# A change to a kernel

A Trainium2 kernel in Tile for eight cores. Each change is traced through the code before it is run; then its result is given, and at the end why.

## The inputs

From the reference program:

~~~python
D_MODEL = 2048
BATCH = 1
SEQ = 1024
DEPTH = 1
D_MIX = D_MODEL
D_ATTN = D_MIX // 2
D_POOL = D_MIX - D_ATTN
HEAD_DIM = 128
N_HEADS = D_ATTN // HEAD_DIM
ROPE_DIM = HEAD_DIM // 4
ROPE_THETA = 500000.0
DILATED_PATTERNS = ((128, 1), (512, 4), (2048, 16))
POOL_WINDOWS = (2, 4, 8, 16)
N_POOL_GROUPS = len(POOL_WINDOWS)
POOL_GROUP_DIM = D_POOL // N_POOL_GROUPS
D_IN = 3 * D_ATTN + D_POOL + D_MIX
LN_EPS = 1e-5
DEEPNORM_ALPHA = (2.0 * DEPTH) ** 0.25
DEEPNORM_BETA = (8.0 * DEPTH) ** -0.25
kernel_name = "hybrid_dilated_attn_pool_deepnorm"
_drawn_inputs = setup_float32
def setup_float32(seed: int = 0) -> dict:
    key = jax.random.key(0)
    ks = jax.random.split(key, 8)
    x = jax.random.normal(ks[0], (BATCH, SEQ, D_MODEL), jnp.float32)
    w_in = jax.random.normal(ks[1], (DEPTH, D_MODEL, D_IN), jnp.float32) * D_MODEL ** -0.5
    w_pool = jax.random.normal(ks[2], (DEPTH, N_POOL_GROUPS, POOL_GROUP_DIM, POOL_GROUP_DIM), jnp.float32) * POOL_GROUP_DIM ** -0.5
    pool_scale = 1.0 + 0.02 * jax.random.normal(ks[3], (DEPTH, D_POOL), jnp.float32)
    w_out = jax.random.normal(ks[4], (DEPTH, D_MIX, D_MODEL), jnp.float32) * (D_MIX ** -0.5) * DEEPNORM_BETA
    ln_gain = 1.0 + 0.02 * jax.random.normal(ks[5], (DEPTH, D_MODEL), jnp.float32)
    ln_bias = 0.02 * jax.random.normal(ks[6], (DEPTH, D_MODEL), jnp.float32)
    return {"x": x, "w_in": w_in, "w_pool": w_pool, "pool_scale": pool_scale,
            "w_out": w_out, "ln_gain": ln_gain, "ln_bias": ln_bias}
def setup_float32(seed=0):
    import zlib
    import numpy as np
    out = dict(_drawn_inputs(seed))
    spreads = {}
    factors = {}
    for name, (base, spread) in spreads.items():
        noise = np.random.default_rng([zlib.crc32(name.encode()), seed]).standard_normal(out[name].shape)
        drawn = base * np.exp(spread * noise) if base else spread * noise
        out[name] = __import__('jax').numpy.asarray(drawn.astype(out[name].dtype))
    for name, factor in factors.items():
        out[name] = (out[name] * factor).astype(out[name].dtype)
    return out
def setup_inputs():
    return {k: jnp.asarray(v).astype(jnp.bfloat16) for k, v in setup_float32(0).items()}
~~~

## The kernel

This version passes the check below.

~~~python
from contextlib import ExitStack
import ml_dtypes
import numpy as np
import concourse.bass as bass
from concourse import mybir
ALL = ("core_a", "core_b", "hbm")
G8 = [list(range(8))]
F32 = mybir.dt.float32
BF16 = mybir.dt.bfloat16
ACTF = mybir.ActivationFunctionType
ALU = mybir.AluOpType
S, D, HD = 1024, 2048, 128
ALPHA = 2.0 ** 0.25
EPS = 1e-5
SCALE = HD ** -0.5
NEG = -1.0e30
def input_shard_spec():
    return {
        "w_out": (None, None, ALL),
        "w_pool": (None, ("core_a", "core_b"), None, "hbm"),
        "pool_scale": (None, ALL),
        "ln_gain": (None, ALL),
        "ln_bias": (None, ALL),
    }
def _tables():
    pos = np.arange(S, dtype=np.float64)
    inv = 500000.0 ** (-(2.0 * np.arange(16, dtype=np.float64)) / 32)
    ang = (pos[None, :].astype(np.float32) * inv[:, None].astype(np.float32)).astype(np.float64)
    cos = np.concatenate([np.cos(ang)] * 2, 0)
    sin = np.concatenate([-np.sin(ang), np.sin(ang)], 0)
    rope = np.stack([cos, sin], 1).astype(np.float32)
    q = np.arange(128)[:, None]
    k = np.arange(S)[None, :] - (S - 128)
    d = q - k
    mult = (d >= 0) * ((d <= 128) * 1 + ((d % 4 == 0) & (d <= 512)) * 1 + (d % 16 == 0) * 1)
    with np.errstate(divide="ignore"):
        bias = np.where(mult > 0, np.log(np.maximum(mult, 1)) / SCALE, NEG).astype(np.float32)
    coef = np.zeros((8, 128, 20), np.float32)
    for c in range(8):
        w = (2, 4, 8, 16)[c // 2]
        for j in range(4):
            coef[c, :, j] = 1.0 if w >= 2 ** (j + 1) else 0.0
        coef[c, :, 4:20] = 1.0 / np.minimum(np.arange(16) + 1, w)
    return rope, bias, coef
def kernel(tc, ins, outs):
    nc = tc.nc
    x, w_in, w_out = ins["x"], ins["w_in"], ins["w_out"]
    out = outs[0]
    rope_np, bias_np, coef_np = _tables()
    rope_d = nc.inline_tensor(rope_np, name="rope_tab")
    bias_d = nc.inline_tensor(bias_np, name="bias_tab")
    coef_d = nc.inline_tensor(coef_np, name="coef_tab")
    id_d = nc.inline_tensor(np.eye(128).astype(ml_dtypes.bfloat16), name="ident_tab")
    pid = nc.sync.partition_id()
    CH = [(i * 256, 256) for i in range(4)]
    with ExitStack() as es:
        cp = es.enter_context(tc.sbuf_pool(name="c", bufs=1))
        wp = es.enter_context(tc.sbuf_pool(name="w", bufs=2))
        pp = es.enter_context(tc.psum_pool(name="p", bufs=1))
        es1 = es.enter_context(ExitStack())
        p1 = es1.enter_context(tc.sbuf_pool(name="ph1", bufs=1))
        ident = cp.tile([128, 128], BF16, name="ident")
        w_sb = [p1.tile([128, 768], BF16, name=f"w{k}") for k in range(16)]
        xr = {}
        xT = [[p1.tile([128, 4, 512], BF16, name=f"xT{ch}_{kg}") for kg in range(4)] for ch in range(2)]
        def load_x(ch, kg):
            t = p1.tile([128, 4, 512], BF16, name="xr", bufs=5)
            xr[ch, kg] = t
            nc.sync.dma_start(out=t[:], in_=x[0, ch * 512:(ch + 1) * 512, kg * 512:(kg + 1) * 512].rearrange("(t p) d -> p t d", p=128))
        def load_w(k):
            src = w_in[0, k * 128:(k + 1) * 128, :].rearrange("p (j c) -> p j c", j=6)
            nc.sync.dma_start(out=w_sb[k][:].rearrange("p (j c) -> p j c", j=6), in_=src[:, :, bass.ds(pid * 128, 128)])
        load_x(0, 0)
        nc.scalar.dma_start(out=ident[:], in_=id_d[:, :])
        for kg in range(4):
            if kg:
                load_x(0, kg)
            for k in range(4):
                load_w(kg * 4 + k)
        rope = cp.tile([32, 2, S], F32, name="rope")
        nc.sync.dma_start(out=rope[:], in_=rope_d[:, :, :])
        coef = cp.tile([128, 20], F32, name="coef")
        nc.sync.dma_start(out=coef[:], in_=coef_d[bass.ds(pid, 1), :, :].rearrange("o p c -> p (o c)"))
        wpool = cp.tile([128, 2, 128], BF16, name="wpool")
        nc.sync.dma_start(out=wpool[:], in_=ins["w_pool"][0, 0].rearrange("(t p) e -> p t e", p=128))
        psc = cp.tile([128, 1], BF16, name="psc")
        nc.sync.dma_start(out=psc[:], in_=ins["pool_scale"][0, :].rearrange("(p o) -> p o", o=1))
        bias = cp.tile([128, S], F32, name="bias")
        nc.sync.dma_start(out=bias[:], in_=bias_d[:, :])
        for kg in range(4):
            load_x(1, kg)
        wo = cp.tile([128, 16, 256], BF16, name="wo")
        nc.sync.dma_start(out=wo[:], in_=w_out[0].rearrange("(k p) d -> p k d", p=128))
        xres = cp.tile([128, 8, 256], BF16, name="xres")
        nc.sync.dma_start(out=xres[:], in_=x[0].rearrange("(t p) d -> p t d", p=128)[:, :, bass.ds(pid * 256, 256)])
        lng_b = cp.tile([128, 256], BF16, name="lng_b")
        lnb_b = cp.tile([128, 256], BF16, name="lnb_b")
        nc.sync.dma_start(out=lng_b[:], in_=ins["ln_gain"][0:1, :].broadcast_to([128, 256]))
        nc.sync.dma_start(out=lnb_b[:], in_=ins["ln_bias"][0:1, :].broadcast_to([128, 256]))
        qT = [cp.tile([128, 512], BF16, name=f"qT{c}") for c in range(2)]
        kT = [cp.tile([128, 512], BF16, name=f"kT{c}") for c in range(2)]
        V = [cp.tile([128, 4, 128], BF16, name=f"V{c}") for c in range(2)]
        sga = [cp.tile([128, 512], F32, name=f"sga{c}") for c in range(2)]
        sgp = [cp.tile([128, 512], F32, name=f"sgp{c}") for c in range(2)]
        ub = cp.tile([128, 16 + S], F32, name="ub")
        yc = [cp.tile([128, 2, n], BF16, name=f"yc{i}") for i, (_, n) in enumerate(CH)]
        yall = [cp.tile([128, 8, 2, n], BF16, name=f"yall{i}") for i, (_, n) in enumerate(CH[:2])]
        pl = [cp.tile([128, 512], BF16, name=f"pl{c}") for c in range(2)]
        plall = [cp.tile([128, 8, 512], BF16, name=f"plall{c}") for c in range(2)]
        st = [cp.tile([128, n // 128, 6], F32, name=f"st{i}") for i, (_, n) in enumerate(CH)]
        stall = [cp.tile([128, 8, n // 128, 6], F32, name=f"stall{i}") for i, (_, n) in enumerate(CH)]
        oc = [cp.tile([128, n // 128, 256], BF16, name=f"oc{i}") for i, (_, n) in enumerate(CH)]
        psc2 = cp.tile([128, 1], F32, name="psc2")
        nc.vector.tensor_scalar_mul(psc2[:], psc[:], 0.5)
        lng = cp.tile([128, 256], F32, name="lng")
        lnb = cp.tile([128, 256], F32, name="lnb")
        nc.gpsimd.tensor_copy(lng[:], lng_b[:])
        nc.gpsimd.tensor_copy(lnb[:], lnb_b[:])
        nc.gpsimd.memset(ub[:, 0:16], 0.0)
        mhalf = cp.tile([128, 1], F32, name="mhalf")
        nc.gpsimd.memset(mhalf[:], -0.5)
        pidv = nc.vector.partition_id()
        SHUF = [(i + 16) % 32 for i in range(32)]
        def bank(b, shape, dt=F32, name=None):
            return pp.tile(shape, dt, tag=f"b{b}", name=name or f"ps{b}")
        evac_n = [0]
        def transposes(ch, kg):
            for h in range(2):
                t = bank(6 + h, [128, 2, 512], BF16, name="tp")
                for kk in range(2):
                    for s in range(4):
                        nc.tensor.transpose(t[:, kk, s * 128:(s + 1) * 128], xr[ch, kg][:, s, (2 * h + kk) * 128:(2 * h + kk + 1) * 128], ident[:])
                dst = xT[ch][kg][:, 2 * h:2 * h + 2, :]
                if evac_n[0] % 2 == 0:
                    nc.vector.tensor_copy(dst, t[:])
                else:
                    nc.scalar.copy(dst, t[:])
                evac_n[0] += 1
        def proj(ch, j, k, ps):
            xk = xT[ch][k // 4][:, k % 4, :]
            if j == 2:
                for s in range(4):
                    nc.tensor.matmul(ps[:, s * 128:(s + 1) * 128], lhsT=xk[:, s * 128:(s + 1) * 128],
                                     rhs=w_sb[k][:, 256:384], start=(k == 0 and s == 0), stop=(k == 15),
                                     skip_group_check=True)
            else:
                nc.tensor.matmul(ps[:], lhsT=w_sb[k][:, j * 128:(j + 1) * 128], rhs=xk, start=(k == 0), stop=(k == 15))
        def evac(ch, j, ps):
            c0 = ch * 512
            if j in (0, 1):
                dst = (qT, kT)[j][ch]
                nc.scalar.copy(dst[:], ps[:])
                sh = wp.tile([32, 512], F32, name="sh", bufs=1)
                nc.vector.stream_shuffle(sh[:], ps[0:32, :], SHUF)
                a = wp.tile([32, 512], F32, name="ra", bufs=1)
                nc.vector.tensor_mul(a[:], ps[0:32, :], rope[:, 0, c0:c0 + 512])
                b = wp.tile([32, 512], F32, name="rb", bufs=1)
                nc.vector.tensor_mul(b[:], sh[:], rope[:, 1, c0:c0 + 512])
                nc.vector.tensor_add(dst[0:32, :], a[:], b[:])
            elif j == 2:
                nc.vector.tensor_copy(V[ch][:].rearrange("p t d -> p (t d)"), ps[:])
            elif j == 3:
                nc.scalar.copy(ub[:, 16 + c0:16 + c0 + 512], ps[:])
            else:
                dst = (sga, sgp)[j - 4][ch]
                th = wp.tile([128, 512], F32, name="th", bufs=1)
                nc.scalar.activation(th[:], ps[:], ACTF.Tanh, scale=0.5)
                nc.vector.scalar_tensor_tensor(dst[:], th[:], 1.0, ps[:], op0=ALU.add, op1=ALU.mult)
        def pool_sums(ch):
            c0 = ch * 512
            prev, off, lo = ub, 16 + c0, 15
            for j in range(4):
                sft = 1 << j
                need = (14, 12, 8, 0)[j]
                n = 512 + need
                t = wp.tile([128, 528], F32, name=f"pt{j % 2}", bufs=1)
                a = prev[:, off - need:off + 512] if j == 0 else prev[:, lo - need:lo + 512]
                b = prev[:, off - need - sft:off + 512 - sft] if j == 0 else prev[:, lo - need - sft:lo + 512 - sft]
                nc.vector.scalar_tensor_tensor(t[:, 0:n], b, coef[:, j:j + 1], a, op0=ALU.mult, op1=ALU.add)
                prev, lo = t, need
            u = ub[:, 16 + c0:16 + c0 + 512]
            if ch == 0:
                nc.vector.tensor_mul(prev[:, 0:16], prev[:, 0:16], coef[:, 4:20])
                nc.vector.tensor_scalar_mul(prev[:, 16:512], prev[:, 16:512], coef[:, 19:20])
                nc.vector.tensor_sub(pl[ch][:], prev[:, 0:512], u)
            else:
                nc.vector.scalar_tensor_tensor(pl[ch][:], prev[:, 0:512], coef[:, 19:20], u, op0=ALU.mult, op1=ALU.subtract)
        def pool_mm(ch):
            sel = wp.tile([128, 2, 512], BF16, name="plsel", bufs=1)
            nc.vector.tensor_copy(sel[:], plall[ch][:, bass.ds((pidv // 2) * 2, 2), :])
            ps = bank(5, [128, 512], name="pops")
            for t in range(2):
                nc.tensor.matmul(ps[:], lhsT=wpool[:, t, :], rhs=sel[:, t, :], start=(t == 0), stop=(t == 1))
            for i in (2 * ch, 2 * ch + 1):
                o = CH[i][0] - ch * 512
                nc.vector.scalar_tensor_tensor(yc[i][:, 1, :], ps[:, o:o + 256], psc2[:], sgp[ch][:, o:o + 256], op0=ALU.mult, op1=ALU.mult)
        def attn(i):
            ch, q0 = i // 4, (i % 4) * 128
            nk = (i + 1) * 128
            b0 = S - nk
            t = wp.tile([128, S], F32, name="at")
            m = wp.tile([128, 2], F32, name="am")
            nh = (nk + 511) // 512
            for h in range(nh):
                w = min(512, nk - h * 512)
                ps = bank(2 + h, [128, 512], name="sps")
                nc.tensor.matmul(ps[:, 0:w], lhsT=qT[ch][:, q0:q0 + 128], rhs=kT[h][:, 0:w], start=True, stop=True)
                nc.vector.tensor_tensor_reduce(t[:, h * 512:h * 512 + w], ps[:, 0:w], bias[:, b0 + h * 512:b0 + h * 512 + w],
                                               1.0, NEG if h == 0 else m[:, 0:1], op0=ALU.add, op1=ALU.max, accum_out=m[:, h:h + 1])
            nm = wp.tile([128, 1], F32, name="nm")
            nc.vector.tensor_scalar_mul(nm[:], m[:, nh - 1:nh], -SCALE)
            P = wp.tile([128, S], BF16, name="aP")
            den = wp.tile([128, 1], F32, name="den")
            nc.scalar.activation(P[:, 0:nk], t[:, 0:nk], ACTF.Exp, bias=nm[:], scale=SCALE, accum_out=den[:])
            rd = wp.tile([128, 1], F32, name="rd")
            nc.vector.reciprocal(rd[:], den[:])
            nc.vector.tensor_scalar_mul(P[:, 0:nk], P[:, 0:nk], rd[:])
            tp = bank(4, [128, S], BF16, name="ptp")
            for j in range(i + 1):
                nc.tensor.transpose(tp[:, j * 128:(j + 1) * 128], P[:, j * 128:(j + 1) * 128], ident[:])
            PT = wp.tile([128, S], BF16, name="aPT")
            nc.scalar.copy(PT[:, 0:nk], tp[:, 0:nk])
            po = bank(5, [128, 128], name="po")
            for j in range(i + 1):
                nc.tensor.matmul(po[:], lhsT=V[j // 4][:, j % 4, :], rhs=PT[:, j * 128:(j + 1) * 128], start=(j == 0), stop=(j == i))
            ci, o = i // 2, (i % 2) * 128
            nc.vector.scalar_tensor_tensor(yc[ci][:, 0, o:o + 128], po[:], 0.5, sga[ch][:, q0:q0 + 128], op0=ALU.mult, op1=ALU.mult)
        def outproj(ci):
            r0, n = CH[ci]
            nb = n // 128
            r = wp.tile([128, nb, 256], F32, name="r")
            for b in range(nb):
                ps = bank(6 + b, [128, 256], name="ops")
                for kk in range(16):
                    tt, R = kk // 8, kk % 8
                    nc.tensor.matmul(ps[:], lhsT=yall[ci][:, R, tt, b * 128:(b + 1) * 128], rhs=wo[:, kk, :], start=(kk == 0), stop=(kk == 15))
                nc.vector.scalar_tensor_tensor(r[:, b, :], xres[:, r0 // 128 + b, :], ALPHA, ps[:], op0=ALU.mult, op1=ALU.add)
                nc.vector.bn_stats(st[ci][:, b, :], r[:, b, :])
            return r
        def finish(ci, r):
            r0, n = CH[ci]
            nb = n // 128
            mv = wp.tile([128, nb, 2], F32, name="mv")
            rs = wp.tile([128, nb], F32, name="rs")
            for b in range(nb):
                nc.vector.bn_aggr(mv[:, b, :], stall[ci][:, :, b, :])
            for b in range(nb):
                nc.vector.tensor_scalar_add(rs[:, b:b + 1], mv[:, b, 1:2], EPS)
                nc.gpsimd.tensor_tensor(rs[:, b:b + 1], rs[:, b:b + 1], mhalf[:], op=ALU.pow)
                z = wp.tile([128, 256], F32, name="z")
                nc.vector.scalar_tensor_tensor(z[:], r[:, b, :], mv[:, b, 0:1], lng[:], op0=ALU.subtract, op1=ALU.mult)
                nc.vector.scalar_tensor_tensor(oc[ci][:, b, :], z[:], rs[:, b:b + 1], lnb[:], op0=ALU.mult, op1=ALU.add)
        def store(ci):
            r0, n = CH[ci]
            for b in range(n // 128):
                nc.sync.dma_start(out=out[0, r0 + b * 128:r0 + (b + 1) * 128, :].rearrange("p (r c) -> p r c", r=8), in_=oall[ci][:, :, b, :])
        def make_gather(cc, nsems):
            sem_i = iter(range(nsems))
            def gather(dst, src, pat):
                s = cc.sems[next(sem_i)]
                n = cc.remote_dma_broadcast_einops(dst[:], src[:], remote_sem=s, repeat=pat)
                cc.wait_inc(s, n, acquire=[dst[:]])
            return gather
        with tc.collective(replica_groups=G8, shared_outs=[t[:] for t in plall + yall], sems=4) as cc:
            gather = make_gather(cc, 4)
            ps = [bank(j, [128, 512], name=f"acc{j}") for j in range(6)]
            for kg in range(4):
                transposes(0, kg)
                for k in range(4 * kg, 4 * kg + 4):
                    for j in range(6):
                        proj(0, j, k, ps[j])
            for j in (3, 0, 1, 2, 4, 5):
                evac(0, j, ps[j])
            pool_sums(0)
            gather(plall[0], pl[0], "R p s -> S p R s")
            for kg in range(4):
                transposes(1, kg)
            for n, j in enumerate((3, 0, 1, 2, 4, 5)):
                b = n % 2
                pb = bank(b, [128, 512], name=f"acc{b}")
                for k in range(16):
                    proj(1, j, k, pb)
                evac(1, j, pb)
                if n == 0:
                    pool_sums(1)
                    gather(plall[1], pl[1], "R p s -> S p R s")
                if n < 4:
                    attn(n)
                if n == 1:
                    pool_mm(0)
                if n == 2:
                    gather(yall[0], yc[0], "R p t s -> S p R t s")
                if n == 4:
                    gather(yall[1], yc[1], "R p t s -> S p R t s")
                    attn(4)
                    attn(5)
            pool_mm(1)
            attn(6)
            attn(7)
        es1.close()
        p2 = es.enter_context(tc.sbuf_pool(name="ph2", bufs=1))
        yall += [p2.tile([128, 8, 2, n], BF16, name=f"yall{i + 2}") for i, (_, n) in enumerate(CH[2:])]
        oall = [p2.tile([128, 8, n // 128, 256], BF16, name=f"oall{i}") for i, (_, n) in enumerate(CH)]
        with tc.collective(replica_groups=G8, shared_outs=[t[:] for t in yall[2:] + stall + oall], sems=10) as cc:
            gather = make_gather(cc, 10)
            gather(yall[2], yc[2], "R p t s -> S p R t s")
            gather(yall[3], yc[3], "R p t s -> S p R t s")
            for ci in range(4):
                r = outproj(ci)
                gather(stall[ci], st[ci], "R p b c -> S p R b c")
                finish(ci, r)
                gather(oall[ci], oc[ci], "R p b c -> S p R b c")
                store(ci)
~~~

## The check

Each version is built for the chip and then run in the instruction-level simulator with its race detector on. The run must end, and the outputs must be finite and agree with the reference within bounds. A version can fail by a data race, a semaphore race, a deadlock, NaN or inf, wrong values, a read of memory that it has not written, or a refusal by the build. The simulator fills memory that was never written with NaN and refuses most reads of bytes that still belong to an earlier tile. Tile gives a tile its slot at its first write; tiles of one tag take their slots in the order in which the code first writes them, while other ready work may be reordered; a deadlock over slots is found when the kernel is built.

## Change 1, to the kernel above

~~~diff
--- before.py
+++ after.py
@@ -35,116 +35,122 @@
     mult = (d >= 0) * ((d <= 128) * 1 + ((d % 4 == 0) & (d <= 512)) * 1 + (d % 16 == 0) * 1)
     with np.errstate(divide="ignore"):
         bias = np.where(mult > 0, np.log(np.maximum(mult, 1)) / SCALE, NEG).astype(np.float32)
-    coef = np.zeros((8, 128, 20), np.float32)
+    sp = np.arange(128)[:, None]
+    so = np.arange(128)[None, :]
+    band = np.zeros((8, 128, 3, 128), np.float32)
     for c in range(8):
         w = (2, 4, 8, 16)[c // 2]
-        for j in range(4):
-            coef[c, :, j] = 1.0 if w >= 2 ** (j + 1) else 0.0
-        coef[c, :, 4:20] = 1.0 / np.minimum(np.arange(16) + 1, w)
-    return rope, bias, coef
+        diag = ((sp <= so) & (so - sp < w)).astype(np.float32)
+        band[c, :, 0] = (so + 128 - sp < w) / w
+        band[c, :, 1] = diag / w - np.eye(128)
+        band[c, :, 2] = diag / np.minimum(so + 1, w) - np.eye(128)
+    band = band.astype(ml_dtypes.bfloat16)
+    return rope, bias, band
 def kernel(tc, ins, outs):
     nc = tc.nc
     x, w_in, w_out = ins["x"], ins["w_in"], ins["w_out"]
     out = outs[0]
-    rope_np, bias_np, coef_np = _tables()
+    rope_np, bias_np, band_np = _tables()
     rope_d = nc.inline_tensor(rope_np, name="rope_tab")
     bias_d = nc.inline_tensor(bias_np, name="bias_tab")
-    coef_d = nc.inline_tensor(coef_np, name="coef_tab")
+    band_d = nc.inline_tensor(band_np, name="band_tab")
     id_d = nc.inline_tensor(np.eye(128).astype(ml_dtypes.bfloat16), name="ident_tab")
-    pid = nc.sync.partition_id()
     CH = [(i * 256, 256) for i in range(4)]
     with ExitStack() as es:
         cp = es.enter_context(tc.sbuf_pool(name="c", bufs=1))
         wp = es.enter_context(tc.sbuf_pool(name="w", bufs=2))
         pp = es.enter_context(tc.psum_pool(name="p", bufs=1))
-        es1 = es.enter_context(ExitStack())
-        p1 = es1.enter_context(tc.sbuf_pool(name="ph1", bufs=1))
+        def bank(b, shape, dt=F32, name=None):
+            return pp.tile(shape, dt, tag=f"b{b}", name=name or f"ps{b}")
         ident = cp.tile([128, 128], BF16, name="ident")
-        w_sb = [p1.tile([128, 768], BF16, name=f"w{k}") for k in range(16)]
-        xr = {}
-        xT = [[p1.tile([128, 4, 512], BF16, name=f"xT{ch}_{kg}") for kg in range(4)] for ch in range(2)]
-        def load_x(ch, kg):
-            t = p1.tile([128, 4, 512], BF16, name="xr", bufs=5)
-            xr[ch, kg] = t
-            nc.sync.dma_start(out=t[:], in_=x[0, ch * 512:(ch + 1) * 512, kg * 512:(kg + 1) * 512].rearrange("(t p) d -> p t d", p=128))
-        def load_w(k):
-            src = w_in[0, k * 128:(k + 1) * 128, :].rearrange("p (j c) -> p j c", j=6)
-            nc.sync.dma_start(out=w_sb[k][:].rearrange("p (j c) -> p j c", j=6), in_=src[:, :, bass.ds(pid * 128, 128)])
-        load_x(0, 0)
-        nc.scalar.dma_start(out=ident[:], in_=id_d[:, :])
-        for kg in range(4):
-            if kg:
-                load_x(0, kg)
-            for k in range(4):
-                load_w(kg * 4 + k)
+        w_sb = [cp.tile([128, 768], BF16, name=f"w{k}") for k in range(16)]
+        xT = [[cp.tile([128, 4, 512] if (ch, kg) == (0, 0) else [128, 8, 4, 64], BF16, name=f"xT{ch}_{kg}") for kg in range(4)] for ch in range(2)]
+        xs = [cp.tile([64, (1536, 2048)[ch]], BF16, name=f"xs{ch}") for ch in range(2)]
+        xsT = [cp.tile([128, (12, 16)[ch], 64], BF16, name=f"xsT{ch}") for ch in range(2)]
         rope = cp.tile([32, 2, S], F32, name="rope")
-        nc.sync.dma_start(out=rope[:], in_=rope_d[:, :, :])
-        coef = cp.tile([128, 20], F32, name="coef")
-        nc.sync.dma_start(out=coef[:], in_=coef_d[bass.ds(pid, 1), :, :].rearrange("o p c -> p (o c)"))
+        band = cp.tile([128, 3, 128], BF16, name="band")
         wpool = cp.tile([128, 2, 128], BF16, name="wpool")
-        nc.sync.dma_start(out=wpool[:], in_=ins["w_pool"][0, 0].rearrange("(t p) e -> p t e", p=128))
         psc = cp.tile([128, 1], BF16, name="psc")
-        nc.sync.dma_start(out=psc[:], in_=ins["pool_scale"][0, :].rearrange("(p o) -> p o", o=1))
         bias = cp.tile([128, S], F32, name="bias")
-        nc.sync.dma_start(out=bias[:], in_=bias_d[:, :])
-        for kg in range(4):
-            load_x(1, kg)
         wo = cp.tile([128, 16, 256], BF16, name="wo")
-        nc.sync.dma_start(out=wo[:], in_=w_out[0].rearrange("(k p) d -> p k d", p=128))
         xres = cp.tile([128, 8, 256], BF16, name="xres")
-        nc.sync.dma_start(out=xres[:], in_=x[0].rearrange("(t p) d -> p t d", p=128)[:, :, bass.ds(pid * 256, 256)])
         lng_b = cp.tile([128, 256], BF16, name="lng_b")
         lnb_b = cp.tile([128, 256], BF16, name="lnb_b")
-        nc.sync.dma_start(out=lng_b[:], in_=ins["ln_gain"][0:1, :].broadcast_to([128, 256]))
-        nc.sync.dma_start(out=lnb_b[:], in_=ins["ln_bias"][0:1, :].broadcast_to([128, 256]))
         qT = [cp.tile([128, 512], BF16, name=f"qT{c}") for c in range(2)]
         kT = [cp.tile([128, 512], BF16, name=f"kT{c}") for c in range(2)]
+        vT = [cp.tile([128, 512], BF16, name=f"vT{c}") for c in range(2)]
         V = [cp.tile([128, 4, 128], BF16, name=f"V{c}") for c in range(2)]
-        sga = [cp.tile([128, 512], F32, name=f"sga{c}") for c in range(2)]
-        sgp = [cp.tile([128, 512], F32, name=f"sgp{c}") for c in range(2)]
-        ub = cp.tile([128, 16 + S], F32, name="ub")
+        sg = [[cp.tile([128, 512], BF16, name=f"sg{t}_{i}") for i in range(2)] for t in range(2)]
+        zs = cp.tile([128, 8, 128], BF16, name="zs")
         yc = [cp.tile([128, 2, n], BF16, name=f"yc{i}") for i, (_, n) in enumerate(CH)]
-        yall = [cp.tile([128, 8, 2, n], BF16, name=f"yall{i}") for i, (_, n) in enumerate(CH[:2])]
+        yall = [cp.tile([128, 2, 8, n], BF16, name=f"yall{i}") for i, (_, n) in enumerate(CH)]
         pl = [cp.tile([128, 512], BF16, name=f"pl{c}") for c in range(2)]
         plall = [cp.tile([128, 8, 512], BF16, name=f"plall{c}") for c in range(2)]
         st = [cp.tile([128, n // 128, 6], F32, name=f"st{i}") for i, (_, n) in enumerate(CH)]
         stall = [cp.tile([128, 8, n // 128, 6], F32, name=f"stall{i}") for i, (_, n) in enumerate(CH)]
         oc = [cp.tile([128, n // 128, 256], BF16, name=f"oc{i}") for i, (_, n) in enumerate(CH)]
         psc2 = cp.tile([128, 1], F32, name="psc2")
-        nc.vector.tensor_scalar_mul(psc2[:], psc[:], 0.5)
-        lng = cp.tile([128, 256], F32, name="lng")
-        lnb = cp.tile([128, 256], F32, name="lnb")
-        nc.gpsimd.tensor_copy(lng[:], lng_b[:])
-        nc.gpsimd.tensor_copy(lnb[:], lnb_b[:])
-        nc.gpsimd.memset(ub[:, 0:16], 0.0)
-        mhalf = cp.tile([128, 1], F32, name="mhalf")
+        mhalf = cp.tile([128, 2], F32, name="mhalf")
+        xr0 = wp.tile([128, 4, 512], BF16, tag="at", name="xr0")
+        def oview(ci):
+            return yall[ci][:].rearrange("p t r n -> p (t r n)").rearrange("p (r b c) -> p r b c", r=8, c=256)
+        shared = [xT[0][1], xT[0][2], xT[0][3]] + xT[1] + plall + yall + stall
+        NS = 25
+        cc = es.enter_context(tc.collective(replica_groups=G8, shared_outs=[t[:] for t in shared], sems=NS))
+        sem_i = iter(range(NS))
+        def gather(dst, src, pat):
+            s = cc.sems[next(sem_i)]
+            n = cc.remote_dma_broadcast_einops(dst, src, remote_sem=s, repeat=pat)
+            cc.wait_inc(s, n, acquire=[dst])
+        es.enter_context(tc.manual_schedule())
+        def load_w(k):
+            src = w_in[0, k * 128:(k + 1) * 128, :].rearrange("p (j c) -> p j c", j=6)
+            nc.sync.dma_start(out=w_sb[k][:].rearrange("p (j c) -> p j c", j=6), in_=src[:, :, bass.ds(pid * 128, 128)])
+        for h in range(2):
+            nc.scalar.dma_start(out=xr0[:, 2 * h:2 * h + 2, :], in_=x[0, h * 256:(h + 1) * 256, 0:512].rearrange("(t p) d -> p t d", p=128))
+        nc.sync.dma_start(out=ident[:], in_=id_d[:, :])
+        pid = nc.sync.partition_id()
+        nc.sync.dma_start(out=xs[0][:], in_=x[0, bass.ds(pid * 64, 64), 512:2048])
+        for k in range(12):
+            load_w(k)
+        nc.sync.dma_start(out=xs[1][:], in_=x[0, bass.ds(pid * 64 + 512, 64), :])
+        for k in range(12, 16):
+            load_w(k)
+        nc.sync.dma_start(out=rope[:], in_=rope_d[:, :, :])
+        nc.sync.dma_start(out=band[:], in_=band_d[bass.ds(pid, 1), :, :, :].rearrange("o p t s -> p (o t) s"))
+        nc.sync.dma_start(out=wpool[:], in_=ins["w_pool"][0, 0].rearrange("(t p) e -> p t e", p=128))
+        nc.sync.dma_start(out=psc[:], in_=ins["pool_scale"][0, :].rearrange("(p o) -> p o", o=1))
+        nc.sync.dma_start(out=bias[:], in_=bias_d[:, :])
+        nc.sync.dma_start(out=xres[:], in_=x[0].rearrange("(t p) d -> p t d", p=128)[:, :, bass.ds(pid * 256, 256)])
+        nc.sync.dma_start(out=wo[:], in_=w_out[0].rearrange("(k p) d -> p k d", p=128))
+        nc.sync.dma_start(out=lng_b[:], in_=ins["ln_gain"][0:1, :].broadcast_to([128, 256]))
+        nc.sync.dma_start(out=lnb_b[:], in_=ins["ln_bias"][0:1, :].broadcast_to([128, 256]))
         nc.gpsimd.memset(mhalf[:], -0.5)
         pidv = nc.vector.partition_id()
         SHUF = [(i + 16) % 32 for i in range(32)]
-        def bank(b, shape, dt=F32, name=None):
-            return pp.tile(shape, dt, tag=f"b{b}", name=name or f"ps{b}")
-        evac_n = [0]
-        def transposes(ch, kg):
+        def share(ch, kg):
+            i = kg - 1 + ch
+            t = bank(6 + i % 2, [128, 4, 64], BF16, name="tps")
+            for k in range(4):
+                nc.tensor.transpose(t[:, k, :], xs[ch][:, (4 * i + k) * 128:(4 * i + k + 1) * 128], ident[0:64, 0:64])
+            nc.vector.tensor_copy(xsT[ch][:, 4 * i:4 * i + 4, :], t[:])
+            gather(xT[ch][kg][:], xsT[ch][:, 4 * i:4 * i + 4, :], "R p k s -> S p R k s")
+        def transposes0():
             for h in range(2):
-                t = bank(6 + h, [128, 2, 512], BF16, name="tp")
-                for kk in range(2):
-                    for s in range(4):
-                        nc.tensor.transpose(t[:, kk, s * 128:(s + 1) * 128], xr[ch, kg][:, s, (2 * h + kk) * 128:(2 * h + kk + 1) * 128], ident[:])
-                dst = xT[ch][kg][:, 2 * h:2 * h + 2, :]
-                if evac_n[0] % 2 == 0:
-                    nc.vector.tensor_copy(dst, t[:])
-                else:
-                    nc.scalar.copy(dst, t[:])
-                evac_n[0] += 1
-        def proj(ch, j, k, ps):
-            xk = xT[ch][k // 4][:, k % 4, :]
-            if j == 2:
-                for s in range(4):
-                    nc.tensor.matmul(ps[:, s * 128:(s + 1) * 128], lhsT=xk[:, s * 128:(s + 1) * 128],
-                                     rhs=w_sb[k][:, 256:384], start=(k == 0 and s == 0), stop=(k == 15),
-                                     skip_group_check=True)
-            else:
-                nc.tensor.matmul(ps[:], lhsT=w_sb[k][:, j * 128:(j + 1) * 128], rhs=xk, start=(k == 0), stop=(k == 15))
+                t = bank(7 - h, [128, 4, 256], BF16, name="tp")
+                for s in range(2):
+                    for kk in range(4):
+                        nc.tensor.transpose(t[:, kk, s * 128:(s + 1) * 128], xr0[:, 2 * h + s, kk * 128:(kk + 1) * 128], ident[:])
+                dst = xT[0][0][:, :, h * 256:(h + 1) * 256]
+                nc.vector.tensor_copy(dst[:, 0:2, :], t[:, 0:2, :])
+                nc.scalar.copy(dst[:, 2:4, :], t[:, 2:4, :])
+        def xcols(ch, k, a, b):
+            t = xT[ch][k // 4]
+            if (ch, k // 4) == (0, 0):
+                return t[:, k, a:b]
+            return t[:, a // 64:b // 64, k % 4, :]
+        def proj(ch, j, k, ps, a=0, b=512):
+            nc.tensor.matmul(ps[:], lhsT=w_sb[k][:, j * 128:(j + 1) * 128], rhs=xcols(ch, k, a, b), start=(k == 0), stop=(k == 15))
         def evac(ch, j, ps):
             c0 = ch * 512
             if j in (0, 1):
@@ -158,52 +164,54 @@
                 nc.vector.tensor_mul(b[:], sh[:], rope[:, 1, c0:c0 + 512])
                 nc.vector.tensor_add(dst[0:32, :], a[:], b[:])
             elif j == 2:
-                nc.vector.tensor_copy(V[ch][:].rearrange("p t d -> p (t d)"), ps[:])
+                nc.scalar.copy(vT[ch][:], ps[:])
             elif j == 3:
-                nc.scalar.copy(ub[:, 16 + c0:16 + c0 + 512], ps[:])
-            else:
-                dst = (sga, sgp)[j - 4][ch]
-                th = wp.tile([128, 512], F32, name="th", bufs=1)
-                nc.scalar.activation(th[:], ps[:], ACTF.Tanh, scale=0.5)
-                nc.vector.scalar_tensor_tensor(dst[:], th[:], 1.0, ps[:], op0=ALU.add, op1=ALU.mult)
-        def pool_sums(ch):
-            c0 = ch * 512
-            prev, off, lo = ub, 16 + c0, 15
+                nc.scalar.copy(pl[ch][:], ps[:])
+                gather(plall[ch][:], pl[ch][:], "R p s -> S p R s")
+        def v_transpose(ch):
+            t = bank(4, [128, 4, 128], BF16, name="vps")
             for j in range(4):
-                sft = 1 << j
-                need = (14, 12, 8, 0)[j]
-                n = 512 + need
-                t = wp.tile([128, 528], F32, name=f"pt{j % 2}", bufs=1)
-                a = prev[:, off - need:off + 512] if j == 0 else prev[:, lo - need:lo + 512]
-                b = prev[:, off - need - sft:off + 512 - sft] if j == 0 else prev[:, lo - need - sft:lo + 512 - sft]
-                nc.vector.scalar_tensor_tensor(t[:, 0:n], b, coef[:, j:j + 1], a, op0=ALU.mult, op1=ALU.add)
-                prev, lo = t, need
-            u = ub[:, 16 + c0:16 + c0 + 512]
-            if ch == 0:
-                nc.vector.tensor_mul(prev[:, 0:16], prev[:, 0:16], coef[:, 4:20])
-                nc.vector.tensor_scalar_mul(prev[:, 16:512], prev[:, 16:512], coef[:, 19:20])
-                nc.vector.tensor_sub(pl[ch][:], prev[:, 0:512], u)
-            else:
-                nc.vector.scalar_tensor_tensor(pl[ch][:], prev[:, 0:512], coef[:, 19:20], u, op0=ALU.mult, op1=ALU.subtract)
-        def pool_mm(ch):
+                nc.tensor.transpose(t[:, j, :], vT[ch][:, j * 128:(j + 1) * 128], ident[:])
+            nc.vector.tensor_copy(V[ch][:], t[:])
+        def gate(t, ps, ch, a, b):
+            th = wp.tile([128, 512], F32, name="th", bufs=1)
+            nc.scalar.activation(th[:, a:b], ps, ACTF.Tanh, scale=0.5)
+            nc.vector.scalar_tensor_tensor(sg[t][ch][:, a:b], th[:, a:b], 1.0, ps, op0=ALU.add, op1=ALU.mult)
+        def pool_z(ch):
             sel = wp.tile([128, 2, 512], BF16, name="plsel", bufs=1)
             nc.vector.tensor_copy(sel[:], plall[ch][:, bass.ds((pidv // 2) * 2, 2), :])
-            ps = bank(5, [128, 512], name="pops")
-            for t in range(2):
-                nc.tensor.matmul(ps[:], lhsT=wpool[:, t, :], rhs=sel[:, t, :], start=(t == 0), stop=(t == 1))
-            for i in (2 * ch, 2 * ch + 1):
-                o = CH[i][0] - ch * 512
-                nc.vector.scalar_tensor_tensor(yc[i][:, 1, :], ps[:, o:o + 256], psc2[:], sgp[ch][:, o:o + 256], op0=ALU.mult, op1=ALU.mult)
-        def attn(i):
+            ps = bank(1, [128, 4, 128], name="zps")
+            for g in range(4):
+                for t in range(2):
+                    nc.tensor.matmul(ps[:, g, :], lhsT=sel[:, t, g * 128:(g + 1) * 128], rhs=wpool[:, t, :],
+                                     start=(g == 0 and t == 0), stop=(t == 1), skip_group_check=True)
+            nc.scalar.copy(zs[:, 4 * ch:4 * ch + 4, :], ps[:])
+        def pool_b(ch):
+            ps = bank(1, [128, 4, 128], name="pops")
+            for g in range(4):
+                G = 4 * ch + g
+                nc.tensor.matmul(ps[:, g, :], lhsT=zs[:, G, :], rhs=band[:, 2 if G == 0 else 1, :],
+                                 start=(g == 0), stop=(G == 0), skip_group_check=True)
+                if G:
+                    nc.tensor.matmul(ps[:, g, :], lhsT=zs[:, G - 1, :], rhs=band[:, 0, :], start=False, stop=True, skip_group_check=True)
+            po = wp.tile([128, 512], F32, name="posb", bufs=1)
+            nc.vector.tensor_scalar_mul(po[:], ps[:].rearrange("p g s -> p (g s)"), psc2[:])
+            return po
+        def pool_y(i, po):
+            o = CH[i][0] % 512
+            nc.vector.tensor_mul(yc[i][:, 1, :], po[:, o:o + 256], sg[1][i // 2][:, o:o + 256])
+            gather(yall[i][:, 1], yc[i][:, 1, :], "R p s -> S p R s")
+        att = {}
+        def attn_s(i):
             ch, q0 = i // 4, (i % 4) * 128
             nk = (i + 1) * 128
             b0 = S - nk
-            t = wp.tile([128, S], F32, name="at")
+            t = wp.tile([128, S], F32, tag="at", name="at")
             m = wp.tile([128, 2], F32, name="am")
             nh = (nk + 511) // 512
             for h in range(nh):
                 w = min(512, nk - h * 512)
-                ps = bank(2 + h, [128, 512], name="sps")
+                ps = bank(2 + (h if i >= 4 else i % 2), [128, 512], name="sps")
                 nc.tensor.matmul(ps[:, 0:w], lhsT=qT[ch][:, q0:q0 + 128], rhs=kT[h][:, 0:w], start=True, stop=True)
                 nc.vector.tensor_tensor_reduce(t[:, h * 512:h * 512 + w], ps[:, 0:w], bias[:, b0 + h * 512:b0 + h * 512 + w],
                                                1.0, NEG if h == 0 else m[:, 0:1], op0=ALU.add, op1=ALU.max, accum_out=m[:, h:h + 1])
@@ -212,102 +220,166 @@
             P = wp.tile([128, S], BF16, name="aP")
             den = wp.tile([128, 1], F32, name="den")
             nc.scalar.activation(P[:, 0:nk], t[:, 0:nk], ACTF.Exp, bias=nm[:], scale=SCALE, accum_out=den[:])
-            rd = wp.tile([128, 1], F32, name="rd")
-            nc.vector.reciprocal(rd[:], den[:])
-            nc.vector.tensor_scalar_mul(P[:, 0:nk], P[:, 0:nk], rd[:])
+            att[i] = P, den
+        def attn_t(i):
+            nk = (i + 1) * 128
+            P, den = att[i]
             tp = bank(4, [128, S], BF16, name="ptp")
             for j in range(i + 1):
                 nc.tensor.transpose(tp[:, j * 128:(j + 1) * 128], P[:, j * 128:(j + 1) * 128], ident[:])
             PT = wp.tile([128, S], BF16, name="aPT")
             nc.scalar.copy(PT[:, 0:nk], tp[:, 0:nk])
-            po = bank(5, [128, 128], name="po")
+            att[i] = PT, den
+        def attn_pv(i):
+            PT, den = att[i]
+            rd = wp.tile([128, 1], F32, name="rd")
+            nc.vector.reciprocal(rd[:], den[:])
+            po = bank(5, [128, 2, 128], name="po")
             for j in range(i + 1):
-                nc.tensor.matmul(po[:], lhsT=V[j // 4][:, j % 4, :], rhs=PT[:, j * 128:(j + 1) * 128], start=(j == 0), stop=(j == i))
+                nc.tensor.matmul(po[:, 0, :], lhsT=PT[:, j * 128:(j + 1) * 128], rhs=V[j // 4][:, j % 4, :], start=(j == 0), stop=(j == i))
+            o = wp.tile([128, 128], BF16, name="osb")
+            nc.scalar.activation(o[:], po[:, 0, :], ACTF.Copy, scale=rd[:])
+            att[i] = po, o
+        def attn_yt(i):
+            po, osb = att.pop(i)
+            nc.tensor.matmul(po[:, 1, :], lhsT=osb[:], rhs=ident[:], start=True, stop=True)
             ci, o = i // 2, (i % 2) * 128
-            nc.vector.scalar_tensor_tensor(yc[ci][:, 0, o:o + 128], po[:], 0.5, sga[ch][:, q0:q0 + 128], op0=ALU.mult, op1=ALU.mult)
-        def outproj(ci):
+            g = sg[0][i // 4][:, (i % 4) * 128:(i % 4 + 1) * 128]
+            nc.vector.scalar_tensor_tensor(yc[ci][:, 0, o:o + 128], po[:, 1, :], 0.5, g, op0=ALU.mult, op1=ALU.mult)
+        def attn_y(ci):
+            gather(yall[ci][:, 0], yc[ci][:, 0, :], "R p s -> S p R s")
+        rr = {}
+        def outproj(ci, b):
             r0, n = CH[ci]
             nb = n // 128
-            r = wp.tile([128, nb, 256], F32, name="r")
-            for b in range(nb):
-                ps = bank(6 + b, [128, 256], name="ops")
-                for kk in range(16):
-                    tt, R = kk // 8, kk % 8
-                    nc.tensor.matmul(ps[:], lhsT=yall[ci][:, R, tt, b * 128:(b + 1) * 128], rhs=wo[:, kk, :], start=(kk == 0), stop=(kk == 15))
-                nc.vector.scalar_tensor_tensor(r[:, b, :], xres[:, r0 // 128 + b, :], ALPHA, ps[:], op0=ALU.mult, op1=ALU.add)
-                nc.vector.bn_stats(st[ci][:, b, :], r[:, b, :])
-            return r
-        def finish(ci, r):
-            r0, n = CH[ci]
-            nb = n // 128
+            if b == 0:
+                rr[ci] = (wp.tile([128, nb, 256], F32, name="r", bufs=3), bank(1 if ci == 2 else 0, [128, 2, 256], name="ops"))
+            r, ps = rr[ci]
+            for kk in range(16):
+                tt, R = 1 - kk // 8, kk % 8
+                nc.tensor.matmul(ps[:, b, :], lhsT=yall[ci][:, tt, R, b * 128:(b + 1) * 128], rhs=wo[:, tt * 8 + R, :], start=(kk == 0), stop=(kk == 15))
+            nc.vector.scalar_tensor_tensor(r[:, b, :], xres[:, r0 // 128 + b, :], ALPHA, ps[:, b, :], op0=ALU.mult, op1=ALU.add)
+            nc.vector.bn_stats(st[ci][:, b, :], r[:, b, :])
+            if b == nb - 1:
+                gather(stall[ci][:], st[ci][:], "R p b c -> S p R b c")
+        fin = {}
+        def finish1(ci):
+            nb = CH[ci][1] // 128
             mv = wp.tile([128, nb, 2], F32, name="mv")
             rs = wp.tile([128, nb], F32, name="rs")
             for b in range(nb):
                 nc.vector.bn_aggr(mv[:, b, :], stall[ci][:, :, b, :])
+            nc.vector.tensor_scalar_add(rs[:], mv[:, :, 1], EPS)
+            nc.gpsimd.tensor_tensor(rs[:], rs[:], mhalf[:, 0:nb], op=ALU.pow)
+            fin[ci] = mv, rs
+        def finish2(ci):
+            r0, n = CH[ci]
+            nb = n // 128
+            r = rr[ci][0]
+            mv, rs = fin[ci]
             for b in range(nb):
-                nc.vector.tensor_scalar_add(rs[:, b:b + 1], mv[:, b, 1:2], EPS)
-                nc.gpsimd.tensor_tensor(rs[:, b:b + 1], rs[:, b:b + 1], mhalf[:], op=ALU.pow)
                 z = wp.tile([128, 256], F32, name="z")
-                nc.vector.scalar_tensor_tensor(z[:], r[:, b, :], mv[:, b, 0:1], lng[:], op0=ALU.subtract, op1=ALU.mult)
-                nc.vector.scalar_tensor_tensor(oc[ci][:, b, :], z[:], rs[:, b:b + 1], lnb[:], op0=ALU.mult, op1=ALU.add)
-        def store(ci):
-            r0, n = CH[ci]
-            for b in range(n // 128):
-                nc.sync.dma_start(out=out[0, r0 + b * 128:r0 + (b + 1) * 128, :].rearrange("p (r c) -> p r c", r=8), in_=oall[ci][:, :, b, :])
-        def make_gather(cc, nsems):
-            sem_i = iter(range(nsems))
-            def gather(dst, src, pat):
-                s = cc.sems[next(sem_i)]
-                n = cc.remote_dma_broadcast_einops(dst[:], src[:], remote_sem=s, repeat=pat)
-                cc.wait_inc(s, n, acquire=[dst[:]])
-            return gather
-        with tc.collective(replica_groups=G8, shared_outs=[t[:] for t in plall + yall], sems=4) as cc:
-            gather = make_gather(cc, 4)
-            ps = [bank(j, [128, 512], name=f"acc{j}") for j in range(6)]
-            for kg in range(4):
-                transposes(0, kg)
-                for k in range(4 * kg, 4 * kg + 4):
-                    for j in range(6):
-                        proj(0, j, k, ps[j])
-            for j in (3, 0, 1, 2, 4, 5):
-                evac(0, j, ps[j])
-            pool_sums(0)
-            gather(plall[0], pl[0], "R p s -> S p R s")
-            for kg in range(4):
-                transposes(1, kg)
-            for n, j in enumerate((3, 0, 1, 2, 4, 5)):
-                b = n % 2
-                pb = bank(b, [128, 512], name=f"acc{b}")
-                for k in range(16):
-                    proj(1, j, k, pb)
-                evac(1, j, pb)
-                if n == 0:
-                    pool_sums(1)
-                    gather(plall[1], pl[1], "R p s -> S p R s")
-                if n < 4:
-                    attn(n)
-                if n == 1:
-                    pool_mm(0)
-                if n == 2:
-                    gather(yall[0], yc[0], "R p t s -> S p R t s")
-                if n == 4:
-                    gather(yall[1], yc[1], "R p t s -> S p R t s")
-                    attn(4)
-                    attn(5)
-            pool_mm(1)
-            attn(6)
-            attn(7)
-        es1.close()
-        p2 = es.enter_context(tc.sbuf_pool(name="ph2", bufs=1))
-        yall += [p2.tile([128, 8, 2, n], BF16, name=f"yall{i + 2}") for i, (_, n) in enumerate(CH[2:])]
-        oall = [p2.tile([128, 8, n // 128, 256], BF16, name=f"oall{i}") for i, (_, n) in enumerate(CH)]
-        with tc.collective(replica_groups=G8, shared_outs=[t[:] for t in yall[2:] + stall + oall], sems=10) as cc:
-            gather = make_gather(cc, 10)
-            gather(yall[2], yc[2], "R p t s -> S p R t s")
-            gather(yall[3], yc[3], "R p t s -> S p R t s")
-            for ci in range(4):
-                r = outproj(ci)
-                gather(stall[ci], st[ci], "R p b c -> S p R b c")
-                finish(ci, r)
-                gather(oall[ci], oc[ci], "R p b c -> S p R b c")
-                store(ci)
+                nc.vector.scalar_tensor_tensor(z[:], r[:, b, :], mv[:, b, 0:1], lng_b[:], op0=ALU.subtract, op1=ALU.mult)
+                nc.vector.scalar_tensor_tensor(oc[ci][:, b, :], z[:], rs[:, b:b + 1], lnb_b[:], op0=ALU.mult, op1=ALU.add)
+            gather(oview(ci), oc[ci][:], "R p b c -> S p R b c")
+            for b in range(nb):
+                nc.sync.dma_start(out=out[0, r0 + b * 128:r0 + (b + 1) * 128, :].rearrange("p (r c) -> p r c", r=8), in_=oview(ci)[:, :, b, :])
+        warm = cp.tile([128, 512], BF16, name="warm")
+        nc.vector.memset(warm[:], 0.0)
+        wps = bank(0, [128, 512], name="warmps")
+        for _ in range(8):
+            nc.tensor.matmul(wps[:], lhsT=warm[:, 0:128], rhs=warm[:], start=True, stop=True)
+        transposes0()
+        share(0, 1)
+        B0 = {3: 0, 0: 1, 1: 2, 2: 3, 4: 4, 5: 5}
+        acc = {j: bank(B0[j], [128, 512], name=f"acc{j}") for j in range(6)}
+        for k in range(16):
+            if k in (1, 3):
+                share(0, (k + 3) // 2)
+            if k >= 11 and k < 15:
+                share(1, k - 11)
+            for j in range(6):
+                proj(0, j, k, acc[j])
+        for j in (3, 0, 1, 2):
+            evac(0, j, acc[j])
+        nc.vector.tensor_scalar_mul(psc2[:], psc[:], 0.5)
+        gate(0, acc[4][:], 0, 0, 512)
+        gate(1, acc[5][:], 0, 0, 512)
+        nb1 = [0]
+        def acc_bank():
+            nb1[0] += 1
+            return 7 - nb1[0] % 2
+        cur = {}
+        def fa(j):
+            cur[j] = bank(acc_bank(), [128, 512], name="acc1")
+            for k in range(8):
+                proj(1, j, k, cur[j])
+        def fb(j):
+            for k in range(8, 16):
+                proj(1, j, k, cur[j])
+            evac(1, j, cur[j])
+        def half(t, i):
+            ps = bank(acc_bank(), [128, 256], name="acch")
+            a = (i - 2) * 256
+            for k in range(16):
+                proj(1, 4 + t, k, ps, a, a + 256)
+            gate(t, ps[:], 1, a, a + 256)
+        fa(3)
+        fb(3)
+        v_transpose(0)
+        fa(0)
+        attn_s(0)
+        fb(0)
+        attn_t(0); attn_s(1)
+        fa(1)
+        pool_z(0)
+        attn_pv(0)
+        fb(1)
+        attn_yt(0); attn_t(1); attn_s(2)
+        po0 = pool_b(0)
+        pool_y(0, po0)
+        pool_y(1, po0)
+        fa(2)
+        attn_pv(1); attn_t(2); attn_s(3)
+        fb(2)
+        attn_yt(1)
+        attn_y(0)
+        attn_pv(2); attn_t(3); attn_s(4)
+        half(1, 2)
+        attn_yt(2); attn_pv(3)
+        v_transpose(1)
+        attn_t(4); attn_s(5)
+        pool_z(1)
+        outproj(0, 0)
+        attn_yt(3)
+        attn_y(1)
+        attn_pv(4); attn_t(5); attn_s(6)
+        po1 = pool_b(1)
+        pool_y(2, po1)
+        outproj(0, 1)
+        half(0, 2)
+        attn_yt(4)
+        attn_pv(5); attn_t(6); attn_s(7)
+        outproj(1, 0)
+        attn_yt(5)
+        attn_y(2)
+        attn_pv(6); attn_t(7)
+        half(1, 3)
+        pool_y(3, po1)
+        finish1(0)
+        half(0, 3)
+        finish2(0)
+        attn_yt(6); attn_pv(7)
+        outproj(1, 1)
+        attn_yt(7)
+        attn_y(3)
+        outproj(2, 0)
+        outproj(2, 1)
+        finish1(1)
+        outproj(3, 0)
+        finish2(1)
+        outproj(3, 1)
+        finish1(2)
+        finish2(2)
+        finish1(3)
+        finish2(3)
~~~

### Trace

1. Hunks, in order.
 - `_tables`: `coef` is replaced by `band` (8,128,3,128) in bf16.
 - Setup: pool `ph1` is gone, and its tiles `w_sb` and `xT` move to `cp`. `xs`, `xsT`, `vT`, `sg`, `zs` and `warm` are new. `yall` becomes [128,2,8,n] for all four chunks, and `oall` becomes a view `oview` of `yall`. `xr0` takes tag `at`.
 - One collective with `NS = 25` replaces two, and `manual_schedule` is entered.
 - Outside `xT[0][0]`, each core transposes its own 64 rows of each chunk of x (`share`), and they are gathered into `xT`. `proj`, V and the gate are rewritten.
 - Pooling becomes matmuls (`pool_z`, `pool_b`) in bank 1.
 - Attention is split into `attn_s/t/pv/yt`. `outproj` runs by halves in banks 0 and 1. `finish1/2` reuse `yall`. The call order is new.

2. `band`. Slot 1 is `diag / w - np.eye(128)`, and slot 0 is `(so + 128 - sp < w) / w`, the tail of the previous block. For w=16 and so=0, sp 113..127 gives 15 terms, and the diagonal supplies the 16th. Slot 2 divides by `min(so+1, w)`, as the old `coef[:,4:20]` did. 1/w and 1/w-1 are exact in bf16; only slot 2 rounds, by about 2^-9 relative. Pooling along sequence and `wpool` along channels commute, so order does not matter.

3. Semaphores. `share` is called for (0,1),(0,2),(0,3) and four times for chunk 1: 7. `evac` with j=3: 2, total 9. `pool_y`: 4, total 13. `attn_y`: 4, total 17. Statistics: 4, total 21. `finish2`: 4, total 25. This equals `NS = 25`, and each semaphore serves one gather, so no increment can meet another wait.

4. SBUF, in bytes per partition.
 - `cp`: ident 256, w 24576, xT 32768, xs 7168, xsT 3584, rope 8192, band 768, wpool 512, psc 32, bias 4096, wo 8192, xres 4096, lng_b and lnb_b 1024, q/k/vT 6144, V 2048, sg 4096, zs 2048, yc 4096, yall 32768, pl 2048, plall 16384, st 256, stall 1536, oc 4096, psc2 and mhalf 64, warm 1024. Sum 171872.
 - `wp`: at 8192, sh/ra/rb/th 8192, plsel and posb 4096, aP 4096, aPT 4096, osb 512, r 6144, z 2048. Sum 37376, plus am, nm, den, rd, mv, rs at two 32-byte slots each: 384. Total 37760.
 - Together 209632. The Trainium skill's SBUF page gives about 208 KiB usable. It fits with about 3,200 left; whether the builder keeps further scratch is not printed.

5. Sharing x. `xs[0]` holds columns 512:2048 of rows pid*64; `share(0,1)` has i=0 and reads columns 0..511 of it, and `share(0,3)` has i=2, ending at 1536. For chunk 1, i=kg ends at 2048. The transpose takes [64,128] with `ident[0:64, 0:64]` to [128,64] bf16 in bank 6 or 7: even count, unit step. `xT[ch][kg]` is [128,8,4,64], and `t[:, a // 64:b // 64, k % 4, :]` returns 8×64 = 512 columns, or 4×64 = 256 for a half. The shape differs from flat `ps[:]`, but element counts and order agree. The shares at k=1 and k=3 precede k=8 and k=12, their users.

6. Do PSUM tags deadlock in the new order?
 - Bank 0: warmps, acc3, ops(0), ops(1), ops(3). `outproj(0,1)` ends before `outproj(1,0)`, and `outproj(1,1)` before `outproj(3,0)`.
 - Bank 1: acc0, zps, pops, zps, pops, ops(2); each is evacuated before the next.
 - Banks 2 and 3: acc1, acc2, then scores.
 - Bank 4: acc4, vps, ptp 0..3, vps, ptp 4..7.
 - Bank 5: acc5, then po, where each `attn_yt(i)` precedes `attn_pv(i+1)`.
 - Banks 6 and 7: transposes, shares, then `acc_bank` alternates 6,7; `fb(3)` comes before `fa(0)`, and `fb(0)` before `fa(1)`.
 No tile waits for one still needed later.

7. Accumulation flags. In `pool_z`, `start=(g == 0 and t == 0)` clears the bank once; g=1,t=0 finds clear bits and overwrites, and t=1 adds. This is the idiom in the Trainium skill's PSUM page. `pool_b` does likewise: G=0 has one matmul, G=1 overwrites then adds slot 0, and G=4 starts and then adds `zs` of block 3. `po[:, 1, :]` uses `start=True` in the bank of `po[:, 0, :]`: bits are cleared, not data, and group 0 is complete. The `ops` halves close the same way.

8. `wp` slots. `den`(i) is freed by pv(i-2): s2 follows pv0, s5 follows pv3, s7 follows pv5. PT(i) needs pv(i-2): t2 follows pv1, t7 follows pv6. `xr0` fills one `at` slot of 4096 bytes and is read in `transposes0` before any scores. `r` has three slots: r3 at `outproj(3, 0)` needs r0, last read in `finish2(0)`, earlier. `mv`/`rs` pairs never exceed two. `posb` po1 lives to `pool_y(3)`, and no later posb exists.

9. Who writes before the readers? `attn_yt(4)` reads `sg[0][1]` 0:128, written by `half(0, 2)`; yt6 follows `half(0, 3)`. `pool_y(2)` follows `half(1, 2)`, and `pool_y(3)` follows `half(1, 3)`. pv4 follows `v_transpose(1)`, which follows `fb(2)`. s4 needs qT[1] and kT[1], from `fb(0)` and `fb(1)`. `outproj(0, 0)` follows both `yall[0]` gathers; `outproj(3, 0)` follows `attn_y(3)` and `pool_y(3)`. `psc2` is written before `pool_b`. `pid` is bound before the first `load_w` call.

10. Attention algebra. `lhsT=PT, rhs=V` gives [q,d], so `scale=rd[:]` is per q partition, where it belongs. The identity matmul turns osb to [d,q]. `wo[:, tt * 8 + R, :]` pairs `yall[:, tt, R]` with the old row order. Copy with a pointer scale is an ACTIVATE with a [128,1] scale, which the Trainium skill's ScalarE page allows.

11. Operands. Each new VectorE op has one PSUM input at most (`gate`, `outproj`, `attn_yt`). The pow on GpSimd reads rs and mhalf [128,2] in SBUF. All compute inputs start at partition 0. ScalarE and VectorE reading one transpose bank in `transposes0` touch a single tile, and Tile orders same-bank pairs.

12. Can a peer's output land in `yall[ci]` while a slow core still reads it in `outproj(ci)`? Core B sends `st[ci]` only after `bn_stats` of both halves, which read r, which read ps after all 16 matmuls. Core A sends `oc[ci]` only after `bn_aggr` over `stall[ci][:, :, b, :]`, all eight ranks, since oc is computed from mv. So every reader of `yall[ci]` precedes every writer through a waited semaphore. `oview` is 8×2×256 = 4096 elements, exactly `yall`'s 2×8×256, and the stores follow its acquire.

13. Do waits cross between cores? Every core runs the same order, and each send depends only on earlier lines, so no cycle forms. Which engine holds `wait_inc` under `manual_schedule` is left out of the printed lines.

14. Weighing: no fault was found. The riskiest new access is the reuse of `yall` for outputs, closed by `bn_aggr` reading all ranks of `stall[ci]` before oc exists. Remaining doubt lies in the about 3,200 spare bytes and builder rules not printed. The forecast is a pass.

Verdict before the run: it passes the check (chance of passing: 79 in 100).

### Result

The version passed the check.

## Why change 1 passed

A near version deadlocked:

~~~text
concourse.bass_interp.DeadlockException: Deadlock detected!
Tile vps_694 (needed by I-695, InstMatmult from kernel.py::174) is waiting for a slot of tag 'b5' of pool 'p' (bufs=1); all of that tag's slots are held by po_687.
If the tiles on a line above must be live at the same time, raise bufs= for their tag or give some of them another tag.
Core 0, ins I-696, InstMatmult from kernel.py::174 deadlocked waiting for instruction I-695, InstMatmult from kernel.py::174 to start in instruction I-696
Core 0, ins I-697, InstMatmult from kernel.py::174 deadlocked waiting for instruction I-696, InstMatmult from kernel.py::174 to start in instruction I-697
[cut]
~~~

From that version to this one:

~~~diff
--- before.py
+++ after.py
@@ -170,5 +170,5 @@
                 gather(plall[ch][:], pl[ch][:], "R p s -> S p R s")
         def v_transpose(ch):
-            t = bank(5, [128, 4, 128], BF16, name="vps")
+            t = bank(4, [128, 4, 128], BF16, name="vps")
             for j in range(4):
                 nc.tensor.transpose(t[:, j, :], vT[ch][:, j * 128:(j + 1) * 128], ident[:])
~~~

The change holds only if every one-slot PSUM tag is released before its next tile needs it, in the order written. The place that the near version breaks is the second `v_transpose` call, `v_transpose(1)`, right after `attn_yt(2); attn_pv(3)`. At that moment the `po` tile of block 3, `bank(5, [128, 2, 128], name="po")`, is live: `attn_pv(3)` has written it, and its last readers sit in `attn_yt(3)`, which comes later, after `outproj(0, 0)`.

In the passing version `t = bank(4, [128, 4, 128], BF16, name="vps")` takes tag `b4`. Its previous holder, `ptp` of block 3, was last read by the `nc.scalar.copy(PT[:, 0:nk], tp[:, 0:nk])` of `attn_t(3)`, earlier in the order, and the next holder is `ptp` of `attn_t(4)`, after `vps` is copied to `V[1]`.

The near version had `bank(5, ...)` there. Its message says `vps_694` waits for tag `b5`, `bufs=1`, held by `po_687`. That is the `po` of block 3, the only `po` live at that call: its release needs `attn_yt(3)`, whose matmul stands behind the transposes in TensorE's order. The first `v_transpose(0)` precedes every `po`, so the message is about the second call. The message gives the held slot and `bufs=1`; that a tile keeps its slot until its last access is how Tile releases tiles.

On a chip. No chip run of this version is shown, and a pass in the simulator leaves that open.

The trace in hindsight. The forecast was right. Step 6 decided it: its bank 4 list, "acc4, vps, ptp 0..3, vps, ptp 4..7", and its bank 5 list, with `attn_yt(i)` before `attn_pv(i+1)`, are the orders that hold, though it did not single out `vps` next to the live `po`. Step 14 named the `yall` reuse as riskiest instead; step 12's argument for that reuse stands.

Recounted: 25 gathers agree; 171872 plus 37760 is 209632, leaving about 3,200 under the usable space of about 208 KiB. The result settles the doubts about space and unprinted builder rules for this check. Step 13 left open which engine holds `wait_inc`: by default none does; later accesses to the acquired buffers wait.

To carry over. When a hand-ordered schedule splits work into stages that share one-slot PSUM tags, list each tag's tiles in written order and check that the last reader of each precedes the first write of the next, including tiles that stay live between two stages.
